# A change to a kernel

A Trainium2 kernel in raw Bass. Each change is traced through the code before it is run; then its result is given, and at the end why.

## The inputs

From the reference program:

~~~python
D_MODEL = 1024
BATCH = 1
SEQ = 2048
DEPTH = 1
CHUNK = 64
D_MIX = D_MODEL
ATTN_WIDTH = D_MIX // 2
HEAD_DIM = 64
N_HEADS = ATTN_WIDTH // HEAD_DIM
N_KV_HEADS = 2
GQA_GROUP = N_HEADS // N_KV_HEADS
WINDOW = 128
WINDOW_CHUNKS = WINDOW // CHUNK
ROPE_THETA = 500000.0
ROPE_DIM = HEAD_DIM // 4
POOL_WIDTH = D_MIX - ATTN_WIDTH
POOL_WINDOWS = (2, 4, 8, 16)
POOL_GROUP = POOL_WIDTH // len(POOL_WINDOWS)
KV_WIDTH = N_KV_HEADS * HEAD_DIM
IN_COLS = ATTN_WIDTH + 2 * KV_WIDTH + POOL_WIDTH
N_EXPERTS = 128
EXPERT_DIM = 256
TOP_K = 8
N_EXPERT_GROUPS = 8
TOPK_GROUPS = 4
ROUTED_SCALE = 2.5
SHARED_DIM = EXPERT_DIM
EXPERT_BLOCK = 128
EPS = 1e-6
N_MOD = 6
kernel_name = "hybrid_swa_sink_pool_moe_adaln_block"
_drawn_inputs = setup_inputs
def setup_inputs(seed: int = 0) -> dict:
    key = jax.random.key(seed)
    ks = jax.random.split(key, 24)
    nrm = lambda k, shape, s: jax.random.normal(k, shape, jnp.float32) * s
    L, D, E, F = DEPTH, D_MODEL, N_EXPERTS, EXPERT_DIM
    x = nrm(ks[0], (BATCH, SEQ, D), 1.0)
    c = nrm(ks[1], (BATCH, D), 1.0)
    offs = jax.random.randint(ks[2], (BATCH, 1), 0, 4096, dtype=jnp.int32)
    positions = (offs + jnp.arange(SEQ, dtype=jnp.int32)[None, :]).astype(jnp.int32)
    return {
        "x": x,
        "c": c,
        "positions": positions,
        "ada_w": nrm(ks[3], (L, D, N_MOD * D), 0.5 * D ** -0.5),
        "ada_b": nrm(ks[4], (L, N_MOD * D), 0.02),
        "norm1_g": 1.0 + nrm(ks[5], (L, D), 0.02),
        "w_in": nrm(ks[6], (L, D, IN_COLS), D ** -0.5),
        "attn_sinks": nrm(ks[7], (L, N_HEADS), 0.5),
        "pool_w": nrm(ks[8], (L, len(POOL_WINDOWS), POOL_GROUP, POOL_GROUP), POOL_GROUP ** -0.5),
        "pool_scale": 1.0 + nrm(ks[9], (L, POOL_WIDTH), 0.1),
        "w_out": nrm(ks[10], (L, D_MIX, D), D_MIX ** -0.5),
        "norm2_g": 1.0 + nrm(ks[11], (L, D), 0.02),
        "w_router": nrm(ks[12], (L, D, E), D ** -0.5),
        "router_bias": nrm(ks[13], (L, E), 0.01),
        "w_gate_e": nrm(ks[14], (L, E, D, F), D ** -0.5),
        "w_up_e": nrm(ks[15], (L, E, D, F), D ** -0.5),
        "w_down_e": nrm(ks[16], (L, E, F, D), F ** -0.5),
        "w_sh_gate": nrm(ks[17], (L, D, SHARED_DIM), D ** -0.5),
        "w_sh_up": nrm(ks[18], (L, D, SHARED_DIM), D ** -0.5),
        "w_sh_down": nrm(ks[19], (L, SHARED_DIM, D), SHARED_DIM ** -0.5),
        "final_g": 1.0 + nrm(ks[20], (D,), 0.02),
    }
def setup_inputs(seed=0):
    import zlib
    import numpy as np
    out = dict(_drawn_inputs(seed))
    spreads = {}
    factors = {'norm1_g': 3.485, 'attn_sinks': 200.0, 'final_g': 26.835}
    for name, (base, spread) in spreads.items():
        noise = np.random.default_rng([zlib.crc32(name.encode()), seed]).standard_normal(out[name].shape)
        drawn = base * np.exp(spread * noise) if base else spread * noise
        out[name] = __import__('jax').numpy.asarray(drawn.astype(out[name].dtype))
    for name, factor in factors.items():
        out[name] = (out[name] * factor).astype(out[name].dtype)
    return out
~~~

## The kernel

This version passes the check below. Parts that the changes do not touch are left out, as marked.

~~~python
import concourse.bass as bass
from concourse import mybir
from contextlib import ExitStack
import numpy as np
P = 128
T = 2048
D = 1024
KD = D // P
NT = T // P
HD = 64
NH = 8
QW = NH * HD
KVW = 2 * HD
PW = 512
NPG = 4
POOL_WINDOWS = (2, 4, 8, 16)
IN = QW + 2 * KVW + PW
ROT = 16
E = 128
F = 256
TOPK = 8
NG = 8
GE = E // NG
TOPG = 4
ROUTED_SCALE = 2.5
EPS = 1e-6
PAD = 2 * T + P
EW = 6144
SLOTS = 4
UNROLL = 8
AHEAD = 4
ACT_PER_TILE = 7
DVE_PER_TILE = 42
SUB = 64
RPE = T // SUB
NUNIT = 256
MINU = E // 2
MAXU = (T * TOPK // SUB + E) // 2
NTABS = 7
GUW = 4096
HALF = 2048
PIECE = 1024
MAGIC = 12582912.0
NEG = -1e30
COLS = dict(ident=P, band0=NPG * P, band=NPG * P, bandp=NPG * P, tri=P, iota=P, base=P,
            sub=4, half=1, inv=ROT, iotag=NG, tok=NT)
AT = {}
# ... lines 48 to 51 left out
NCONST = _n
def constants():
    c = np.zeros((P, NCONST), np.float32)
    def put(name, a):
        at, w = AT[name]
        c[:, at:at + w] = np.broadcast_to(a, (P, w))
# ... lines 58 to 81 left out
    def __init__(self, eng, sem):
        self.eng, self.sem, self.base, self.n = eng, sem, 0, 0
    def link(self, ins):
        ins.then_inc(self.sem, 1)
        self.n += 1
        self.wait()
    def mark(self, ins):
        ins.then_inc(self.sem, 1)
        self.n += 1
    def wait(self):
        self.eng.wait_ge(self.sem, self.base + self.n)
def build(nc, A, out):
    f32, i32, u32, bf16 = mybir.dt.float32, mybir.dt.int32, mybir.dt.uint32, mybir.dt.bfloat16
    ALU, ACT, AX = mybir.AluOpType, mybir.ActivationFunctionType, mybir.AxisListType
    ctx = ExitStack()
    ctx.enter_context(nc.allow_non_contiguous_dma(reason="a few small vectors, columns of 4 bytes"))
    with ctx:
        def sb(name, shape, dt=f32):
            return ctx.enter_context(nc.sbuf_tensor(name, shape, dt))
        def sem(name):
            return ctx.enter_context(nc.semaphore(name))
        h2_tab = nc.dram_tensor("h2_tab", [T, D], f32).ap()
        acc_tab = nc.dram_tensor("acc_tab", [2 * T + P, D], f32).ap()
        rec_tab = nc.dram_tensor("rec_tab", [E * T + P, 2], i32).ap()
        hT_tab = nc.dram_tensor("hT_tab", [T, D], f32).ap()
        rec_sub = rec_tab.rearrange("(b r) a -> b (r a)", r=SUB)
        cst = sb("cst", [P, NCONST])
        def C(name):
            at, w = AT[name]
            return cst[:, at:at + w]
        ident = C("ident")
        f32r = mybir.dt.float32r
        arena = sb("arena", [P, 48000])
# ... lines 115 to 126 left out
        S = arena[:, 33792:48000]
        cut = [0]
        def take(*shape):
            n = int(np.prod(shape))
            a = S[:, cut[0]:cut[0] + n]
            cut[0] += n
            if len(shape) == 2:
                a = a.rearrange("p (a b) -> p a b", a=shape[0])
            return a
# ... lines 136 to 139 left out
        PT = sc
# ... lines 141 to 169 left out
        NPC = 5
        PCW = 4 * 512
        NPIECE = 3 * KD
# ... lines 173 to 179 left out
        smallc = sb("smallc", [P, 256])
        col = lambda n, w=1: smallc[:, n:n + w]
        ssq1, v1, l1, y1, t1, r1 = (col(n) for n in range(6))
        ssq2, v2, l2, y2, t2, r2 = (col(n) for n in range(6, 12))
# ... lines 184 to 197 left out
        tab = cst[0:1, AT["band0"][0]:AT["band0"][0] + NTABS * P].bitcast(i32)
        nu_i = sb("nu_i", [1, 1], i32)
        rec = sb("rec", [P, UNROLL, 2], i32)
        rec_last = sb("rec_last", [P, 2], i32)
        PB = ctx.enter_context(nc.psum_tensor("PB", [P, 8, 512], f32))
        B = [PB[:, n, :] for n in range(8)]
        names = """c_wt c_cst c_pos c_pc0 c_pc1 c_pc2 c_pc3 c_pc4 c_win0 c_win1 c_win2 c_win3 c_small c_vec c_rest c_bias c_wo0 c_wo1 settled a_wi v_wi v_fold v_xl z_pool z_fill z_rec z_dve
            p_pc p_bc p_xT p_sc p_rk p_proj p_bd p_h2T p_PT p_rt p_pv p_py p_qkT p_wo
            a_c a_trig a_xT a_exp a_qk a_u a_h2T a_PT a_rt a_v a_aT a_qkT a_sq1 a_y1 a_sq2 a_y2 a_ch
            v_cb v_sum v_bc v_trig v_wo v_x1 v_sub v_v1 v_v2 v_h2 v_P v_rank v_recs v_rope v_mx v_PT v_yT v_mask v_xn v_ch v_c16
            s_xin s_xres st_x1 st_h2 st_hT st_rec
            sh_x0 sh_x1 sh_x2 sh_x3 sh_gu sh_eg sh_h sh_hp sh_hT sh_y sh_ys sh_st
            e_off e_row e_tab e_rec e_rf e_rT v_rec v_rec_last
            w_g w_u w_d v_cg a_cd xg_r0 xg_r1 xg_r2 xg_r3 xg_used gu_done eg_done h_ready hT_p hT_a xgT_a xgT_v y_done y_v added
            f_ib0 f_ib1 f_ib2 f_ib3 f_ib4 f_add f_in0 f_in1 f_in2 f_in3 f_in4 f_sq f_v f_ln f_y f_out f_st f_g f_go f_ch""".split()
        s = {n: sem(n) for n in names}
        def W8(eng, name, val):
            if isinstance(val, int) and val <= 0:
                return
            eng.wait_ge(s[name], val)
        def settle(eng):
            eng.sem_inc(s["settled"], 1)
        def ok(j):
            return not isinstance(j, int) or 0 <= j < NT
        def tiles(eng, step, chain=None, per_tile=0, between={}):
            for i in range(-2, 2):
                step(i)
                if i in between:
                    between[i]()
            if chain:
                n0 = chain.n
            with eng.Fori(2, 14) as i:
                if chain:
                    chain.base, chain.n = eng.snap(i * per_tile + (n0 - 2 * per_tile)), 0
                step(i)
                if chain:
                    assert chain.n == per_tile, ("per tile", chain.n)
            if chain:
                chain.base, chain.n = 0, n0 + 12 * per_tile
            for i in range(14, 18):
                step(i)
                if i in between:
                    between[i]()
        def rows(table, i):
            return table[bass.ds(i * P, P), :]
        def over(name, width, at, dt=f32):
            return nc.alloc_sbuf_tensor_at(name, [P, width], dt, offset=arena_at + 4 * at)
        RING = arena[:, 0:SLOTS * EW]
        WBG = [arena[:, 24576 + n * GUW:24576 + (n + 1) * GUW].rearrange("p (a k n) -> p k a n", a=2, k=KD) for n in range(2)]
        WBGf = [arena[:, 24576 + n * GUW:24576 + (n + 1) * GUW] for n in range(2)]
        WBD = arena[:, 32768:34816]
# ... lines 249 to 255 left out
        RF = arena[:, 25600:26112].bitcast(i32).rearrange("p (c r a) -> p c r a", c=4, a=2)
        RFf = arena[:, 25600:26112].rearrange("p (c r a) -> p c r a", c=4, a=2)
        RK = arena[:, 26112:26624].rearrange("p (k n r) -> p k n r", k=2, n=2)
        RI = over("RI", 2 * NUNIT, 47488, i32)
        RW = over("RW", NUNIT, 47232)
        SHS = 2
        shw = arena[:, SHS * EW:(SHS + 1) * EW]
        xTs = [arena[:, 18432 + n * D:18432 + (n + 1) * D].rearrange("p (k n) -> p k n", k=KD) for n in range(4)]
        egs, hbs = arena[:, 45824:46080], arena[:, 46080:46336]
        hTs = [arena[:, 45312 + n * F:45312 + (n + 1) * F].rearrange("p (k n) -> p k n", k=2) for n in range(2)]
        yss = [arena[:, 22528:23552], arena[:, 23552:24576]]
        FG = arena[:, 43904:44928]
        WRAW = over("WRAW", KD * IN, KD * IN)
        WI = over("WI", 2 * KD * IN, 0, f32r)
        w_hi, w_lo = (WI[:, n * KD * IN:(n + 1) * KD * IN].rearrange("p (k n) -> p k n", k=KD) for n in range(2))
        XT = over("XT", 2 * D, 34816, f32r)
# ... lines 272 to 280 left out
        def _(sp):
# ... lines 282 to 288 left out
            def piece(m):
                q, k = m // KD, m % KD
                W8(sp, "p_pc", m - NPC + 1)
                sp.dma_start(pieces[m % NPC], ada_w[k][:, PCW * q:PCW * (q + 1)]).then_inc(s[f"c_pc{m % NPC}"], 16)
# ... lines 293 to 329 left out
            sp.dma_start(w_rt, A["w_router"][0].rearrange("(p k) n -> p k n", p=P)).then_inc(s["c_rest"], 16)
            def step(i):
                if ok(i + 2) and not (isinstance(i, int) and i <= 0):
                    W8(sp, "p_xT", i + 2)
# ... lines 334 to 346 left out
            def gate_up(n, e):
                at = n * EW
                g = A["w_sh_gate"][0:1] if e is None else A["w_gate_e"][0, bass.ds(e, 1)]
                u = A["w_sh_up"][0:1] if e is None else A["w_up_e"][0, bass.ds(e, 1)]
                sp.dma_start(RING[:, at:at + HALF], g.rearrange("a (p k) n -> p (a k n)", p=P)).then_inc(s["w_g"], 16)
                sp.dma_start(RING[:, at + HALF:at + GUW], u.rearrange("a (p k) n -> p (a k n)", p=P)).then_inc(s["w_u"], 16)
            def down(n, e):
                at = n * EW + GUW
                d = A["w_sh_down"][0:1] if e is None else A["w_down_e"][0, bass.ds(e, 1)]
                sp.dma_start(RING[:, at:at + HALF], d.rearrange("a (p k) n -> p (a k n)", p=P)).then_inc(s["w_d"], 16)
            def gate_up_after(n, e):
                sp.wait_ge(s["w_g"], 16 * e + 16)
                sp.wait_ge(s["w_u"], 16 * e + 16)
                gate_up(n, e)
            def down_after(n, e):
                sp.wait_ge(s["w_d"], 16 * e + 16)
                down(n, e)
            def shared_rows(j):
                sp.wait_ge(s["st_hT"], 16 * (j + 1))
                sp.dma_start(xTs[j % 4].rearrange("p k n -> p (k n)"), hT_tab[j * P:(j + 1) * P, :]).then_inc(s[f"sh_x{j % 4}"], 16)
            def first_rows():
                sp.wait_ge(s["v_xn"], NT)
                for j in range(4):
                    shared_rows(j)
            def shared_weights():
                sp.wait_ge(s["p_proj"], NT)
                gate_up(SHS, None)
                down(SHS, None)
            tiles(sp, step, between={NT - 2: shared_weights, NT - 1: first_rows})
            gate_up_after(0, 0)
            down_after(0, 0)
            for j in range(NT):
                if j + 4 < NT:
                    sp.wait_ge(s["sh_gu"], j + 1)
                    shared_rows(j + 4)
# ... lines 382 to 394 left out
            def freed(sem, u):
                sp.wait_ge(s[sem], u)
                settle(sp)
            def last_unit(e):
                at = tab[0:1, 6 * P + e:6 * P + e + 1] if isinstance(e, int) else tab[0:1, bass.ds(e + 6 * P, 1)]
                return sp.value_load(at, min_val=1, max_val=MAXU)
# ... lines 401 to 448 left out
        def _(g):
# ... lines 450 to 453 left out
            for n in range(2):
                g.dma_start(acc_tab[2 * T + n:2 * T + n + 1, :], zeros).then_inc(s["added"], 16)
            def step(i):
                if ok(i - 2):
                    W8(g, "v_recs", i - 1)
                    settle(g)
                    for j in range(TOPK):
                        g.indirect_dma_start(rec_tab, bass.IndirectOffsetOnAxis(ap=posi[:, j:j + 1], axis=0),
                                             recs[:, j, :].bitcast(i32), None).then_inc(s["st_rec"], 16)
            g.wait_ge(s["z_fill"], 80)
            tiles(g, step)
            def gather(n):
                settle(g)
                g.indirect_dma_start(xg[n % AHEAD], None, h2_tab,
                                     bass.IndirectOffsetOnAxis(ap=rec[:, n % UNROLL, 0:1], axis=0),
                                     bounds_check=T - 1, oob_is_err=False).then_inc(s[f"xg_r{n % AHEAD}"], 16)
# ... lines 470 to 509 left out
        def _(act):
            ch = Chain(act, s["a_ch"])
            A_ = nc.scalar.activation
# ... lines 513 to 517 left out
            def w_in_high():
                for k in range(KD):
                    act.wait_ge(s[f"c_win{k // 2}"], 16)
                    nc.scalar.copy(WI[:, k * IN:(k + 1) * IN], WRAW[:, k * IN:(k + 1) * IN]).then_inc(s["a_wi"], 1)
            def step(i):
# ... lines 523 to 526 left out
                if ok(i - 1):
# ... lines 528 to 530 left out
                    W8(act, "v_v2", i)
                    ch.link(A_(l2, v2, ACT.Ln))
                    A_(y2, l2, ACT.Exp, scale=-0.5).then_inc(s["a_y2"], 1)
                if ok(i):
# ... lines 535 to 537 left out
                if ok(i + 2):
                    W8(act, "s_xin", 16 * i + 48)
                    ch.link(A_(sq, xin, ACT.Square, accum_out=ssq1))
                    act.sem_inc(s["a_sq1"], 1)
                    W8(act, "v_v1", i + 3)
                    ch.link(A_(l1, v1, ACT.Ln))
                    A_(y1, l1, ACT.Exp, scale=-0.5).then_inc(s["a_y1"], 1)
                if ok(i + 1):
# ... lines 546 to 548 left out
                    if ok(i):
                        W8(act, "p_bd", i + 1)
                        ch.link(A_(uP, uC, ACT.Copy))
                    A_(uC[:, 0:256], B[5][:, 256:512], ACT.Copy)
                    A_(uC[:, 256:512], B[6][:, 0:256], ACT.Copy).then_inc(s["a_u"], 1)
                if ok(i - 1):
                    if isinstance(i, int) and i == NT:
                        shared_silu(0)
                    W8(act, "p_h2T", i)
                    W8(act, "st_hT", 16 * (i - 1))
                    A_(h2T[:, 0:4, :], B[2].rearrange("p (a b) -> p a b", a=4), ACT.Copy)
                    A_(h2T[:, 4:8, :], B[3].rearrange("p (a b) -> p a b", a=4), ACT.Copy).then_inc(s["a_h2T"], 1)
                if ok(i):
                    W8(act, "p_PT", i + 1)
                    A_(PT[:, 0:4, :], B[0].rearrange("p (a b) -> p a b", a=4), ACT.Copy).then_inc(s["a_PT"], 1)
                if ok(i - 1):
                    if isinstance(i, int) and i == NT:
                        shared_hidden(0)
                        shared_silu(1)
                    W8(act, "p_rt", i)
                    W8(act, "v_mask", i - 1)
                    A_(scores, B[6][:, 0:E], ACT.Exp, scale=-1.0).then_inc(s["a_rt"], 1)
                if ok(i):
                    W8(act, "p_pv", i + 1)
                    A_(mixT[:, 0:4, :], B[0].rearrange("p (a b) -> p a b", a=4), ACT.Copy).then_inc(s["a_aT"], 1)
                if ok(i + 1):
                    if ok(i):
                        ch.link(A_(vE[HD:P, :], vC[HD:P, :], ACT.Copy))
                    A_(vE[0:HD, :], B[5][0:HD, P:2 * P], ACT.Copy)
                    A_(vC, B[5][:, P:2 * P], ACT.Copy).then_inc(s["a_v"], 1)
                if ok(i + 1):
                    W8(act, "p_qkT", i + 2)
                    A_(qT, B[6].rearrange("p (a b) -> p a b", a=4), ACT.Copy)
                    if ok(i):
                        ch.link(A_(kb[:, HD:P], kb[:, 3 * HD:4 * HD], ACT.Copy))
                    A_(kb[:, P:2 * P], B[7][:, 0:P], ACT.Copy)
                    A_(kb[:, 0:HD], B[7][:, 0:HD], ACT.Copy).then_inc(s["a_qkT"], 1)
            def shared_silu(j):
                act.wait_ge(s["sh_gu"], j + 1)
                W8(act, "sh_h", j)
                A_(egs, B[0 if j % 2 else 7][:, 0:F], ACT.Silu).then_inc(s["sh_eg"], 1)
            def shared_hidden(j):
                act.wait_ge(s["sh_hp"], j + 1)
                W8(act, "sh_y", j - 1)
                A_(hTs[j % 2], B[1][:, (j % 2) * F:(j % 2 + 1) * F].rearrange("p (a b) -> p a b", a=2), ACT.Copy).then_inc(s["sh_hT"], 1)
            act.wait_ge(s["v_wo"], 1)
            tiles(act, step, ch, ACT_PER_TILE, between={-2: w_in_high})
            for j in range(2, NT):
                shared_hidden(j - 1)
                shared_silu(j)
            shared_hidden(NT - 1)
            act.wait_ge(s["e_tab"], 1)
            nu = act.value_load(nu_i[0:1, 0:1], min_val=MINU, max_val=MAXU)
            def silu():
                A_(eg, B[7][:, 0:F], ACT.Silu).then_inc(s["eg_done"], 1)
            def rows_upper():
                A_(xTm[:, 0:4, :], B[2].rearrange("p (a b) -> p a b", a=4), ACT.Copy).then_inc(s["xgT_a"], 1)
            def hidden_T():
                A_(hT, B[6][:, 0:F].rearrange("p (a b) -> p a b", a=2), ACT.Copy).then_inc(s["hT_a"], 1)
            def down_copy(at):
                nc.scalar.copy(WBD, RING[:, bass.ds(act.snap(at + GUW), HALF)]).then_inc(s["a_cd"], 1)
# ... lines 610 to 650 left out
        def _(v):
            ch = Chain(v, s["v_ch"])
            V = nc.vector
# ... lines 654 to 677 left out
            LIM = 3.1415925
# ... lines 679 to 690 left out
            def modulation(q, acc, banks, dst):
# ... lines 692 to 694 left out
                for j in range(4):
# ... lines 696 to 698 left out
                    if scale:
                        v.wait_ge(s["c_small"], 32 if q else 16)
                        V.scalar_tensor_tensor(out=part, in0=banks[j % len(banks)], scalar=1.0, in1=part, op0=ALU.add, op1=ALU.mult).then_inc(s["v_bc"], 1)
                    else:
                        V.tensor_copy(part, banks[j % len(banks)]).then_inc(s["v_bc"], 1)
            modulation(0, B[0], (B[1], B[2], B[3], B[4]), ((B1, False), (A1, True)))
            def w_in_low():
                for k in range(KD):
                    v.wait_ge(s["a_wi"], k + 1)
                    hi, lo = (WI[:, n * KD * IN + k * IN:n * KD * IN + (k + 1) * IN] for n in range(2))
                    V.tensor_tensor(lo, WRAW[:, k * IN:(k + 1) * IN], hi.bitcast(f32), ALU.subtract).then_inc(s["v_wi"], 1)
            def second_third():
                modulation(1, B[0], (B[1], B[0]), ((G1, False), (B2, False)))
                v.wait_ge(s["z_fill"], 80)
                v.wait_ge(s["added"], 32)
            def rstd_begin(ssq, vv, ready, n):
                W8(v, ready[0], n)
                V.tensor_scalar(vv, ssq, 1.0 / D, EPS, ALU.mult, ALU.add).then_inc(s[ready[1]], 1)
            def rstd_end(vv, y, t, r, ready, got, n):
                W8(v, got, n)
                W8(v, ready, n)
                link(V.tensor_tensor(t, y, y, ALU.mult))
                link(V.tensor_tensor(t, t, vv, ALU.mult))
                link(V.tensor_scalar(t, t, -0.5, 1.5, ALU.mult, ALU.add))
                link(V.tensor_tensor(r, t, y, ALU.mult))
            def shared_gated(j):
                v.wait_ge(s["sh_eg"], j + 1)
                W8(v, "sh_hp", j)
                V.tensor_tensor(hbs.rearrange("t (k p) -> t p k", k=2), egs.rearrange("t (p k) -> t p k", k=2),
                                B[0 if j % 2 else 7][:, F:2 * F].rearrange("t (p k) -> t p k", k=2), ALU.mult).then_inc(s["sh_h"], 1)
            def shared_out(j):
                v.wait_ge(s["sh_y"], j + 1)
                W8(v, "sh_st", 16 * (j - 1))
                V.tensor_tensor(yss[j % 2][:, 0:512], B[4], G2[:, 0:512], ALU.mult)
                V.tensor_tensor(yss[j % 2][:, 512:1024], B[5], G2[:, 512:1024], ALU.mult).then_inc(s["sh_ys"], 1)
            def shared(j):
                shared_gated(j)
                shared_out(j - 1)
            def step(i):
                last_tile = isinstance(i, int) and i == NT
                if ok(i - 1):
                    W8(v, "p_wo", i)
                    W8(v, "s_xres", 16 * i)
                    V.tensor_tensor(x1[:, 0:512], B[4], xres[:, 0:512], ALU.add)
                    V.tensor_tensor(x1[:, 512:1024], B[5], xres[:, 512:1024], ALU.add).then_inc(s["v_x1"], 1)
                if ok(i + 1):
                    W8(v, "a_xT", i + 2)
# ... lines 746 to 763 left out
                if ok(i - 2):
# ... lines 765 to 768 left out
                    V.tensor_copy(recs[:, :, 1], s8)
                    tk = toki[:, bass.ds(i - 2, 1)] if not isinstance(i, int) else toki[:, i - 2:i - 1]
                    V.tensor_copy(recs[:, :, 0].bitcast(i32), tk.to_broadcast([P, TOPK])).then_inc(s["v_recs"], 1)
                if ok(i - 1):
                    rstd_end(v2, y2, t2, r2, "v_v2", "a_y2", i)
                    W8(v, "v_x1", i)
                    W8(v, "st_h2", 16 * (i - 1))
                    W8(v, "p_h2T", i - 1)
                    link(V.scalar_tensor_tensor(out=tmpf, in0=x1, scalar=r2, in1=A2, op0=ALU.mult, op1=ALU.mult))
                    V.tensor_tensor(h2.rearrange("t (k p) -> t p k", k=KD), tmpf.rearrange("t (p k) -> t p k", k=KD),
                                    B2.rearrange("t (p k) -> t p k", k=KD), ALU.add).then_inc(s["v_h2"], 1)
                if ok(i + 2):
                    rstd_begin(ssq1, v1, ("a_sq1", "v_v1"), i + 3)
                if ok(i):
                    W8(v, "a_exp", i + 1)
                    link(V.tensor_reduce(sden, sc, AX.X, ALU.add))
                    link(V.tensor_tensor(sden, sden, sexp, ALU.add))
                    link(V.reciprocal(sinv, sden))
# ... lines 787 to 790 left out
                if ok(i + 1):
                    W8(v, "a_qk", i + 2)
                    W8(v, "a_trig", 1)
                    cosv = trig[:, 0, bass.ds(i + 1, 1), :] if not isinstance(i, int) else trig[:, 0, i + 1:i + 2, :]
                    sinv_ = trig[:, 1, bass.ds(i + 1, 1), :] if not isinstance(i, int) else trig[:, 1, i + 1:i + 2, :]
                    V.tensor_tensor(ropeA, qk[:, :, 0:ROT], cosv.to_broadcast([P, NH + 2, ROT]), ALU.mult)
                    V.tensor_tensor(ropeB[:, :, 0:8], qk[:, :, 8:16], sinv_[:, :, 0:8].to_broadcast([P, NH + 2, 8]), ALU.mult)
# ... lines 798 to 805 left out
                if ok(i + 2):
                    rstd_end(v1, y1, t1, r1, "v_v1", "a_y1", i + 3)
                    W8(v, "p_xT", i + 2)
                    link(V.scalar_tensor_tensor(out=xn, in0=xin, scalar=r1, in1=A1, op0=ALU.mult, op1=ALU.mult))
                    V.tensor_tensor(xn, xn, B1, ALU.add).then_inc(s["v_xn"], 1)
                if last_tile:
                    shared_gated(0)
                    shared(1)
                if ok(i - 1):
                    W8(v, "a_rt", i)
                    W8(v, "c_rest", 32)
                    link(V.tensor_scalar_add(scores, scores, 1.0))
                    link(V.reciprocal(scores, scores))
                    link(V.tensor_tensor(choice, scores, rbias[:, :], ALU.add))
                    settle(v)
# ... lines 821 to 833 left out
                    link(V.tensor_scalar(gneg, gm, -1.0, 1e30, ALU.add, ALU.mult))
                    cv = choice.rearrange("p (g n) -> p g n", g=NG)
                    link(V.tensor_tensor(cv, cv, gm.unsqueeze(2).to_broadcast([P, NG, GE]), ALU.mult))
                    link(V.tensor_tensor(cv, cv, gneg.unsqueeze(2).to_broadcast([P, NG, GE]), ALU.add))
                    settle(v)
                    if last_tile:
                        shared(2)
                    link(V.max(m8, choice))
                    settle(v)
                    V.max_index(ei[:, :], m8, choice)
                    settle(v)
                    link(V.match_replace(repl, m8, choice, -3e38))
                    W8(v, "p_rk", i - 1)
# ... lines 847 to 855 left out
                    v.sem_inc(s["v_mask"], 1)
            def last_third():
                modulation(2, B[2], (B[3], B[2]), ((A2, True), (G2, False)))
                v.wait_ge(s["c_wt"], 32)
                v.wait_ge(s["c_wo0"], 32)
                for k in range(4):
                    V.tensor_tensor(w_out[:, k, :], w_out[:, k, :], G1, ALU.mult).then_inc(s["v_fold"], 1)
                v.wait_ge(s["c_wo1"], 16)
                for k in range(4, KD):
                    V.scalar_tensor_tensor(out=w_out[:, k, :], in0=w_out[:, k, :], scalar=pscale[:, k - 4:k - 3], in1=G1, op0=ALU.mult, op1=ALU.mult).then_inc(s["v_fold"], 1)
            tiles(v, step, ch, DVE_PER_TILE, between={-2: w_in_low, -1: second_third, 0: last_third, NT: lambda: shared(3)})
            shared(4)
            cnt, nsub, cum, le = rk, scores, choice, repl
            link(V.tensor_tensor(cnt, base, C("base"), ALU.subtract))
            link(V.tensor_scalar(nsub, cnt, 1.0 / SUB, 63.0 / 128, ALU.mult, ALU.add))
            link(V.tensor_scalar(nsub, nsub, MAGIC, None, ALU.add))
            link(V.tensor_scalar(nsub, nsub, -MAGIC, 1.0, ALU.add, ALU.max))
            link(V.memset(sg[:, 0:E], 1.0))
# ... lines 874 to 877 left out
                V.tensor_reduce(slot[:, n:n + 1], le, AX.X, ALU.add)
                link(V.tensor_tensor(sg[:, 0:E], le, cum, ALU.mult))
                link(V.tensor_reduce(first[:, n:n + 1], sg[:, 0:E], AX.X, ALU.max))
            link(V.tensor_tensor(first, C("sub"), first, ALU.subtract))
            link(V.scalar_tensor_tensor(out=first, in0=slot, scalar=float(RPE), in1=first, op0=ALU.mult, op1=ALU.add))
            V.tensor_scalar(recb[:, :], first, float(E * RPE), None, ALU.min).then_inc(s["e_off"], 1)
            shared(5)
            link(V.tensor_scalar(lc, slot, float(E - 1), None, ALU.min))
            link(V.tensor_scalar(lq, lc, 0.25, -0.375, ALU.mult, ALU.add))
            link(V.tensor_scalar(lq, lq, MAGIC, None, ALU.add))
            link(V.tensor_scalar(lq, lq, -MAGIC, -4.0, ALU.add, ALU.mult))
            link(V.tensor_tensor(lq, lq, lc, ALU.add))
            V.tensor_scalar(offf[:, 0:4], lq, float(EW), None, ALU.mult)
# ... lines 891 to 894 left out
            link(V.tensor_scalar(last, last, MAGIC, None, ALU.add))
            V.tensor_scalar(offf[:, 6:7], last, -MAGIC, None, ALU.add)
            link(V.tensor_scalar(units, cum[:, E - 1:E], 0.5, 0.25, ALU.mult, ALU.add))
            link(V.tensor_scalar(units, units, MAGIC, None, ALU.add))
            link(V.tensor_scalar(units, units, -MAGIC, None, ALU.add))
            V.tensor_copy(nu_i[:, :], units[0:1, :]).then_inc(s["e_off"], 1)
            shared(6)
            shared(7)
            v.wait_ge(s["e_row"], 1)
            V.tensor_copy(tab[:, 0:512], B[6][0:1, :])
            V.tensor_copy(tab[:, 512:512 + 3 * P], B[3][0:1, 0:3 * P]).then_inc(s["e_tab"], 1)
            shared(8)
            shared(9)
            shared(10)
            v.wait_ge(s["e_rec"], 64)
            for h in range(2):
                hs = slice(h * SUB, (h + 1) * SUB)
                V.tensor_copy(RK[:, 0, :, hs], RF[:, 2 * h:2 * h + 2, :, 0])
                last_ = V.tensor_copy(RK[:, 1, :, hs], RFf[:, 2 * h:2 * h + 2, :, 1])
            last_.then_inc(s["e_rf"], 1)
            shared(11)
            v.wait_ge(s["e_rT"], 1)
            V.tensor_copy(RI[:, 0:NUNIT], B[2][:, 0:NUNIT])
# ... lines 918 to 924 left out
            def gu_copy(n, u):
                at = v.value_load(tab[0:1, 2 * P + u:2 * P + u + 1] if isinstance(u, int) else tab[0:1, bass.ds(u + 2 * P, 1)], min_val=0, max_val=(SLOTS - 1) * EW)
                need = v.value_load(tab[0:1, 4 * P + u:4 * P + u + 1] if isinstance(u, int) else tab[0:1, bass.ds(u + 4 * P, 1)], min_val=32, max_val=16 * (E + 1))
                v.wait_ge(s["w_g"], need)
                settle(v)
                v.wait_ge(s["w_u"], need)
                settle(v)
                V.tensor_copy(WBGf[n % 2], RING[:, bass.ds(at, GUW)]).then_inc(s["v_cg"], 1)
            def rows_lower():
                V.tensor_copy(xTm[:, 4:8, :], B[3].rearrange("p (a b) -> p a b", a=4)).then_inc(s["xgT_v"], 1)
            def gated():
                V.tensor_tensor(hb.rearrange("t (k p) -> t p k", k=2), eg.rearrange("t (p k) -> t p k", k=2),
                                B[7][:, F:2 * F].rearrange("t (p k) -> t p k", k=2), ALU.mult).then_inc(s["h_ready"], 1)
# ... lines 938 to 978 left out
            def add(n):
                lo, hi = groups[n]
                v.wait_ge(s[f"f_in{n}"], 16)
                v.wait_ge(s[f"f_ib{n}"], 16)
                for t in range(lo, hi):
                    V.tensor_tensor(fa[:, t, :], fa[:, t, :], fb[:, t, :], ALU.add).then_inc(s["f_add"], 1)
# ... lines 985 to 1004 left out
        def _(pe):
            mm, tr = nc.tensor.matmul, nc.tensor.transpose
            pe.wait_ge(s["v_cb"], 1)
            def piece(m, bank):
                k = m % KD
                pe.wait_ge(s[f"c_pc{m % NPC}"], 16 * (m // NPC + 1))
                for j in range(4):
                    last = mm(bank[32 * j:32 * j + 32, :], cb[:, k, 32 * j:32 * j + 32], pieces[m % NPC][:, 512 * j:512 * (j + 1)],
                              start=(k == 0), stop=(k == KD - 1))
                last.then_inc(s["p_pc"], 1)
            def spread(q, banks):
                pe.wait_ge(s["v_sum"], q + 1)
                for j in range(4):
                    if len(banks) < 4 and j >= 2:
                        pe.wait_ge(s["v_bc"], 4 * q + j - 1)
                    mm(banks[j % len(banks)], ident[:, 32 * j:32 * j + 1].to_broadcast([P, P]), mod_b[:, q],
                       start=True, stop=True).then_inc(s["p_bc"], 1)
            for m in range(KD):
                piece(m, B[0])
            pe.wait_ge(s["c_cst"], 16)
            spread(0, (B[1], B[2], B[3], B[4]))
            def between_products(i, n):
                if i == -1:
                    for m in ((8, 9, 10, 11), (12, 13), (14, 15))[n]:
                        piece(m, B[0])
                if i == 0:
                    for m in ((16, 17, 18, 19, 20), (21, 22), (23,))[n]:
                        piece(m, B[2])
            gu_view = lambda w: w.rearrange("p (a n) -> p a n", a=2)[:, :, 0:F]
            def shared_gate_up(j, ks):
                bank = B[0 if j % 2 else 7]
                for k in ks:
                    last = mm(bank, xTs[j % 4][:, k, :], gu_view(arena[:, SHS * EW + k * F:SHS * EW + k * F + GUW]), start=(k == 0), stop=(k == KD - 1))
                return last
            def shared_begin(j):
                pe.wait_ge(s[f"sh_x{j % 4}"], 16 * (j // 4 + 1))
                W8(pe, "sh_h", j - 1)
                shared_gate_up(j, range(0, KD // 2))
            def shared_hidden(j):
                pe.wait_ge(s["sh_h"], j + 1)
                for k in range(2):
                    last = tr(B[1][:, (j % 2) * F + k * P:(j % 2) * F + (k + 1) * P], hbs[:, k * P:(k + 1) * P], ident)
                last.then_inc(s["sh_hp"], 1)
            def shared_end(j):
                shared_gate_up(j, range(KD // 2, KD)).then_inc(s["sh_gu"], 1)
            def shared_down(j):
                pe.wait_ge(s["sh_hT"], j + 1)
                W8(pe, "sh_ys", j)
                for c in range(2):
                    for k in range(2):
                        at = SHS * EW + GUW + k * D + c * 512
                        last = mm(B[4 + c], hTs[j % 2][:, k, :], arena[:, at:at + 512], start=(k == 0), stop=(k == 1))
                last.then_inc(s["sh_y"], 1)
            def shared(j):
                shared_begin(j)
                if j:
                    shared_hidden(j - 1)
                shared_end(j)
                if j:
                    shared_down(j - 1)
            def shared_first():
                pe.wait_ge(s["w_g"], 16)
                pe.wait_ge(s["w_u"], 16)
                pe.wait_ge(s["w_d"], 16)
                shared(0)
            def shared_next():
                shared(2)
                shared(3)
            def transposes(banks, src, name):
                for k in range(KD):
                    last = tr(B[banks[k // 4]][:, (k % 4) * P:(k % 4 + 1) * P], src[:, k * P:(k + 1) * P], ident)
                last.then_inc(s[name], 1)
            def step(i):
                if ok(i + 1):
                    if isinstance(i, int) and i in (-1, 1):
                        pe.wait_ge(s["v_bc"], 4 if i < 0 else 12)
                    W8(pe, "v_xn", i + 2)
                    transposes((2, 3), xn, "p_xT")
                if ok(i):
                    W8(pe, "a_qkT", i + 1)
                    if isinstance(i, int) and i == 0:
                        pe.wait_ge(s["v_bc"], 8)
                    settle(pe)
# ... lines 1088 to 1108 left out
                if ok(i + 1):
                    W8(pe, "a_xT", i + 2)
                    W8(pe, "v_x1", i)
                    if isinstance(i, int) and i == -1:
                        pe.wait_ge(s["v_wi"], KD)
                    for n, w in ((0, 512), (1, 512), (2, 256)):
# ... lines 1115 to 1122 left out
                        for k in range(KD):
                            last = mm(B[4 + n][:, 0:w], xl[:, k, :], w_hi[:, k, cs], start=False, stop=(k == KD - 1))
                        if n == 2:
                            last.then_inc(s["p_proj"], 1)
                        if isinstance(i, int):
                            between_products(i, n)
                if ok(i - 1):
                    W8(pe, "v_h2", i)
                    transposes((2, 3), h2, "p_h2T")
                if ok(i):
                    W8(pe, "v_P", i + 1)
                    for h in range(NH):
                        last = tr(B[h // 4][:, (h % 4) * P:(h % 4 + 1) * P], sc[:, h, :], ident)
                    last.then_inc(s["p_PT"], 1)
                    W8(pe, "v_mx", i + 1)
                    W8(pe, "c_wt", 32)
                    for g_ in range(NPG):
                        last = mm(B[7][:, g_ * P:(g_ + 1) * P], poolw[:, g_, :], mx[:, g_, :], start=True, stop=True)
                    last.then_inc(s["p_py"], 1)
                if ok(i - 1):
                    if isinstance(i, int) and i == NT:
                        shared(1)
                    W8(pe, "a_h2T", i)
                    W8(pe, "c_rest", 32)
                    if ok(i + 1):
                        W8(pe, "a_u", i + 2)
                    W8(pe, "v_rank", i - 1)
                    for k in range(KD):
                        last = mm(B[6][:, 0:E], h2T[:, k, :], w_rt[:, k, :], start=(k == 0), stop=(k == KD - 1))
                    last.then_inc(s["p_rt"], 1)
                if ok(i):
# ... lines 1154 to 1156 left out
                    O = B[0].rearrange("p (a b) -> p a b", a=4)
# ... lines 1158 to 1172 left out
                if ok(i):
                    W8(pe, "v_yT", i + 1)
                    if ok(i + 1):
                        W8(pe, "a_qk", i + 2)
                        W8(pe, "a_u", i + 2)
                    first = isinstance(i, int) and i == 0
                    if first:
                        spread(2, (B[3], B[2]))
                    ks = (0, 1, 2, 3, 4, 5, 6, 7) if first else (4, 5, 6, 7, 0, 1, 2, 3)
                    for n in range(2):
                        if n == 1 and ok(i + 1):
                            W8(pe, "a_v", i + 2)
                        for k in ks:
                            if n == 0 and k == 0:
                                W8(pe, "a_aT", i + 1)
                            if n == 0 and first:
                                W8(pe, "v_fold", k + 1)
                            last = mm(B[4 + n], mixT[:, k, :], w_out[:, k, n * 512:(n + 1) * 512], start=(k == ks[0]), stop=(k == ks[-1]))
                    last.then_inc(s["p_wo"], 1)
            pe.wait_ge(s["v_wo"], 1)
            tiles(pe, step, between={-1: lambda: spread(1, (B[1], B[0])), NT - 1: shared_first, NT: shared_next})
            for j in range(4, 8):
                shared(j)
            pe.wait_ge(s["e_off"], 2)
            for c in range(NTABS):
                row = mm(B[6 if c < 4 else 3][0:1, (c % 4) * P:(c % 4 + 1) * P], offf[:, c:c + 1], ident, start=True, stop=True)
            row.then_inc(s["e_row"], 1)
            for j in range(8, 12):
                shared(j)
            pe.wait_ge(s["e_rf"], 1)
            for k in range(2):
                for n in range(2):
                    last = tr(B[2][:, (2 * k + n) * P:(2 * k + n + 1) * P], RK[:, k, n, :], ident)
            last.then_inc(s["e_rT"], 1)
            for j in range(12, NT):
                shared(j)
            shared_hidden(NT - 1)
            pe.wait_ge(s["v_rec"], 1)
            pe.wait_ge(s["xg_r0"], 16)
# ... lines 1212 to 1215 left out
            def gate_up(n, wa):
                for k in range(KD):
                    mm(B[7][0:SUB, :], xTm[:, k, 0:SUB], wa(k), start=(k == 0), stop=(k == KD - 1))
                    last = mm(B[7][SUB:P, :], xTm[:, k, SUB:P], WBG[n % 2][:, k], start=(k == 0), stop=(k == KD - 1))
                last.then_inc(s["gu_done"], 1)
            def down(c, wa):
                for k in range(2):
                    mm(B[4 + c][0:SUB, :], hT[:, k, 0:SUB], wa(k), start=(k == 0), stop=(k == 1))
                    last = mm(B[4 + c][SUB:P, :], hT[:, k, SUB:P], WBD[:, k * D + c * 512:k * D + (c + 1) * 512], start=(k == 0), stop=(k == 1))
                return last
            def hidden_T():
                for k in range(2):
                    last = tr(B[6][:, k * P:(k + 1) * P], hb[:, k * P:(k + 1) * P], ident)
                return last
# ... lines 1230 to 1271 left out
_INS = ["x", "c", "positions", "ada_w", "ada_b", "norm1_g", "w_in", "attn_sinks", "pool_w", "pool_scale", "w_out",
        "norm2_g", "w_router", "router_bias", "w_gate_e", "w_up_e", "w_down_e", "w_sh_gate", "w_sh_up", "w_sh_down",
        "final_g"]
def kernel(**inputs):
# ... lines 1276 to 1282 left out
    for name in _INS + ["consts"]:
        a = arrays[f"in_{name}"]
        aps[name] = nc.dram_tensor(f"in_{name}", a.shape, mybir.dt.from_np(a.dtype), kind="ExternalInput").ap()
    o = nc.dram_tensor("out_0", (T, D), mybir.dt.float32, kind="ExternalOutput").ap()
# ... lines 1287 to 1290 left out
~~~

## The check

Each version is built for the chip and then run in the instruction-level simulator with its race detector on. The run must end, and the outputs must be finite and agree with the reference within bounds. A version can fail by a data race, a semaphore race, a deadlock, NaN or inf, wrong values, a read of memory that it has not written, or a refusal by the build. The simulator fills memory that was never written with NaN and refuses most reads of bytes that still belong to an earlier tile. The race detector takes semaphore waits and drains, with what follows from them, as order. Queue order serves between TensorE's matmuls and transposes, except in the row-tile case below; on another engine it does not order a compute instruction's write after an earlier compute instruction's read, whatever the distance. It also counts as data races, when nothing orders them, two engines on one PSUM bank and 32-partition quadrant, reads included; two matmuls from different row tiles of one tiling mode into one bank and quadrant; and two Pool instructions in which different Q7 cores both read or both write the same 16 partitions, the cores being counted from each operand's start partition. A wait on an engine's compute instruction covers its earlier compute instructions. Most reads of SBUF or PSUM bytes last written under another tensor's name are refused, padding included.

## Change 1, to the kernel above

~~~diff
--- before.py
+++ after.py
@@ -201,6 +201,8 @@
         rec_last = sb("rec_last", [P, 2], i32)
         PB = ctx.enter_context(nc.psum_tensor("PB", [P, 8, 512], f32))
         B = [PB[:, n, :] for n in range(8)]
+        def shared_bank(j):
+            return B[5] if j == 0 else B[0 if j % 2 else 7]
         names = """c_wt c_cst c_pos c_pc0 c_pc1 c_pc2 c_pc3 c_pc4 c_win0 c_win1 c_win2 c_win3 c_small c_vec c_rest c_bias c_wo0 c_wo1 settled a_wi v_wi v_fold v_xl z_pool z_fill z_rec z_dve
             p_pc p_bc p_xT p_sc p_rk p_proj p_bd p_h2T p_PT p_rt p_pv p_py p_qkT p_wo
             a_c a_trig a_xT a_exp a_qk a_u a_h2T a_PT a_rt a_v a_aT a_qkT a_sq1 a_y1 a_sq2 a_y2 a_ch
@@ -261,8 +263,8 @@
         SHS = 2
         shw = arena[:, SHS * EW:(SHS + 1) * EW]
         xTs = [arena[:, 18432 + n * D:18432 + (n + 1) * D].rearrange("p (k n) -> p k n", k=KD) for n in range(4)]
-        egs, hbs = arena[:, 45824:46080], arena[:, 46080:46336]
-        hTs = [arena[:, 45312 + n * F:45312 + (n + 1) * F].rearrange("p (k n) -> p k n", k=2) for n in range(2)]
+        egs, hbs = arena[:, 45312:45568], arena[:, 45568:45824]
+        hTs = [arena[:, 46208 + n * F:46208 + (n + 1) * F].rearrange("p (k n) -> p k n", k=2) for n in range(2)]
         yss = [arena[:, 22528:23552], arena[:, 23552:24576]]
         FG = arena[:, 43904:44928]
         WRAW = over("WRAW", KD * IN, KD * IN)
@@ -371,8 +373,9 @@
             def shared_weights():
                 sp.wait_ge(s["p_proj"], NT)
                 gate_up(SHS, None)
+                first_rows()
                 down(SHS, None)
-            tiles(sp, step, between={NT - 2: shared_weights, NT - 1: first_rows})
+            tiles(sp, step, between={NT - 2: shared_weights})
             gate_up_after(0, 0)
             down_after(0, 0)
             for j in range(NT):
@@ -552,8 +555,12 @@
                     A_(uC[:, 0:256], B[5][:, 256:512], ACT.Copy)
                     A_(uC[:, 256:512], B[6][:, 0:256], ACT.Copy).then_inc(s["a_u"], 1)
                 if ok(i - 1):
+                    if isinstance(i, int) and i == NT - 1:
+                        shared_silu(0)
                     if isinstance(i, int) and i == NT:
-                        shared_silu(0)
+                        for j in range(2):
+                            shared_hidden(j)
+                            shared_silu(j + 1)
                     W8(act, "p_h2T", i)
                     W8(act, "st_hT", 16 * (i - 1))
                     A_(h2T[:, 0:4, :], B[2].rearrange("p (a b) -> p a b", a=4), ACT.Copy)
@@ -563,8 +570,8 @@
                     A_(PT[:, 0:4, :], B[0].rearrange("p (a b) -> p a b", a=4), ACT.Copy).then_inc(s["a_PT"], 1)
                 if ok(i - 1):
                     if isinstance(i, int) and i == NT:
-                        shared_hidden(0)
-                        shared_silu(1)
+                        shared_hidden(2)
+                        shared_silu(3)
                     W8(act, "p_rt", i)
                     W8(act, "v_mask", i - 1)
                     A_(scores, B[6][:, 0:E], ACT.Exp, scale=-1.0).then_inc(s["a_rt"], 1)
@@ -586,14 +593,14 @@
             def shared_silu(j):
                 act.wait_ge(s["sh_gu"], j + 1)
                 W8(act, "sh_h", j)
-                A_(egs, B[0 if j % 2 else 7][:, 0:F], ACT.Silu).then_inc(s["sh_eg"], 1)
+                A_(egs, shared_bank(j)[:, 0:F], ACT.Silu).then_inc(s["sh_eg"], 1)
             def shared_hidden(j):
                 act.wait_ge(s["sh_hp"], j + 1)
                 W8(act, "sh_y", j - 1)
                 A_(hTs[j % 2], B[1][:, (j % 2) * F:(j % 2 + 1) * F].rearrange("p (a b) -> p a b", a=2), ACT.Copy).then_inc(s["sh_hT"], 1)
             act.wait_ge(s["v_wo"], 1)
             tiles(act, step, ch, ACT_PER_TILE, between={-2: w_in_high})
-            for j in range(2, NT):
+            for j in range(4, NT):
                 shared_hidden(j - 1)
                 shared_silu(j)
             shared_hidden(NT - 1)
@@ -725,7 +732,7 @@
                 v.wait_ge(s["sh_eg"], j + 1)
                 W8(v, "sh_hp", j)
                 V.tensor_tensor(hbs.rearrange("t (k p) -> t p k", k=2), egs.rearrange("t (p k) -> t p k", k=2),
-                                B[0 if j % 2 else 7][:, F:2 * F].rearrange("t (p k) -> t p k", k=2), ALU.mult).then_inc(s["sh_h"], 1)
+                                shared_bank(j)[:, F:2 * F].rearrange("t (p k) -> t p k", k=2), ALU.mult).then_inc(s["sh_h"], 1)
             def shared_out(j):
                 v.wait_ge(s["sh_y"], j + 1)
                 W8(v, "sh_st", 16 * (j - 1))
@@ -777,6 +784,8 @@
                     link(V.scalar_tensor_tensor(out=tmpf, in0=x1, scalar=r2, in1=A2, op0=ALU.mult, op1=ALU.mult))
                     V.tensor_tensor(h2.rearrange("t (k p) -> t p k", k=KD), tmpf.rearrange("t (p k) -> t p k", k=KD),
                                     B2.rearrange("t (p k) -> t p k", k=KD), ALU.add).then_inc(s["v_h2"], 1)
+                if isinstance(i, int) and i == NT - 1:
+                    shared_gated(0)
                 if ok(i + 2):
                     rstd_begin(ssq1, v1, ("a_sq1", "v_v1"), i + 3)
                 if ok(i):
@@ -809,8 +818,9 @@
                     link(V.scalar_tensor_tensor(out=xn, in0=xin, scalar=r1, in1=A1, op0=ALU.mult, op1=ALU.mult))
                     V.tensor_tensor(xn, xn, B1, ALU.add).then_inc(s["v_xn"], 1)
                 if last_tile:
-                    shared_gated(0)
                     shared(1)
+                    shared(2)
+                    shared(3)
                 if ok(i - 1):
                     W8(v, "a_rt", i)
                     W8(v, "c_rest", 32)
@@ -837,7 +847,7 @@
                     link(V.tensor_tensor(cv, cv, gneg.unsqueeze(2).to_broadcast([P, NG, GE]), ALU.add))
                     settle(v)
                     if last_tile:
-                        shared(2)
+                        shared(4)
                     link(V.max(m8, choice))
                     settle(v)
                     V.max_index(ei[:, :], m8, choice)
@@ -863,8 +873,8 @@
                 v.wait_ge(s["c_wo1"], 16)
                 for k in range(4, KD):
                     V.scalar_tensor_tensor(out=w_out[:, k, :], in0=w_out[:, k, :], scalar=pscale[:, k - 4:k - 3], in1=G1, op0=ALU.mult, op1=ALU.mult).then_inc(s["v_fold"], 1)
-            tiles(v, step, ch, DVE_PER_TILE, between={-2: w_in_low, -1: second_third, 0: last_third, NT: lambda: shared(3)})
-            shared(4)
+            tiles(v, step, ch, DVE_PER_TILE, between={-2: w_in_low, -1: second_third, 0: last_third, NT: lambda: shared(5)})
+            shared(6)
             cnt, nsub, cum, le = rk, scores, choice, repl
             link(V.tensor_tensor(cnt, base, C("base"), ALU.subtract))
             link(V.tensor_scalar(nsub, cnt, 1.0 / SUB, 63.0 / 128, ALU.mult, ALU.add))
@@ -881,7 +891,7 @@
             link(V.tensor_tensor(first, C("sub"), first, ALU.subtract))
             link(V.scalar_tensor_tensor(out=first, in0=slot, scalar=float(RPE), in1=first, op0=ALU.mult, op1=ALU.add))
             V.tensor_scalar(recb[:, :], first, float(E * RPE), None, ALU.min).then_inc(s["e_off"], 1)
-            shared(5)
+            shared(7)
             link(V.tensor_scalar(lc, slot, float(E - 1), None, ALU.min))
             link(V.tensor_scalar(lq, lc, 0.25, -0.375, ALU.mult, ALU.add))
             link(V.tensor_scalar(lq, lq, MAGIC, None, ALU.add))
@@ -898,12 +908,10 @@
             link(V.tensor_scalar(units, units, MAGIC, None, ALU.add))
             link(V.tensor_scalar(units, units, -MAGIC, None, ALU.add))
             V.tensor_copy(nu_i[:, :], units[0:1, :]).then_inc(s["e_off"], 1)
-            shared(6)
-            shared(7)
+            shared(8)
             v.wait_ge(s["e_row"], 1)
             V.tensor_copy(tab[:, 0:512], B[6][0:1, :])
             V.tensor_copy(tab[:, 512:512 + 3 * P], B[3][0:1, 0:3 * P]).then_inc(s["e_tab"], 1)
-            shared(8)
             shared(9)
             shared(10)
             v.wait_ge(s["e_rec"], 64)
@@ -1032,7 +1040,7 @@
                         piece(m, B[2])
             gu_view = lambda w: w.rearrange("p (a n) -> p a n", a=2)[:, :, 0:F]
             def shared_gate_up(j, ks):
-                bank = B[0 if j % 2 else 7]
+                bank = shared_bank(j)
                 for k in ks:
                     last = mm(bank, xTs[j % 4][:, k, :], gu_view(arena[:, SHS * EW + k * F:SHS * EW + k * F + GUW]), start=(k == 0), stop=(k == KD - 1))
                 return last
@@ -1050,6 +1058,7 @@
             def shared_down(j):
                 pe.wait_ge(s["sh_hT"], j + 1)
                 W8(pe, "sh_ys", j)
+                W8(pe, "v_x1", NT)
                 for c in range(2):
                     for k in range(2):
                         at = SHS * EW + GUW + k * D + c * 512
@@ -1065,11 +1074,14 @@
             def shared_first():
                 pe.wait_ge(s["w_g"], 16)
                 pe.wait_ge(s["w_u"], 16)
+                pe.wait_ge(s["v_x1"], NT - 1)
+                shared(0)
+            def shared_second():
                 pe.wait_ge(s["w_d"], 16)
-                shared(0)
+                shared(1)
             def shared_next():
-                shared(2)
-                shared(3)
+                shared(4)
+                shared(5)
             def transposes(banks, src, name):
                 for k in range(KD):
                     last = tr(B[banks[k // 4]][:, (k % 4) * P:(k % 4 + 1) * P], src[:, k * P:(k + 1) * P], ident)
@@ -1126,6 +1138,10 @@
                             last.then_inc(s["p_proj"], 1)
                         if isinstance(i, int):
                             between_products(i, n)
+                if isinstance(i, int) and i == NT - 1:
+                    shared_first()
+                if isinstance(i, int) and i == NT:
+                    shared(2)
                 if ok(i - 1):
                     W8(pe, "v_h2", i)
                     transposes((2, 3), h2, "p_h2T")
@@ -1141,7 +1157,7 @@
                     last.then_inc(s["p_py"], 1)
                 if ok(i - 1):
                     if isinstance(i, int) and i == NT:
-                        shared(1)
+                        shared(3)
                     W8(pe, "a_h2T", i)
                     W8(pe, "c_rest", 32)
                     if ok(i + 1):
@@ -1182,6 +1198,8 @@
                     for n in range(2):
                         if n == 1 and ok(i + 1):
                             W8(pe, "a_v", i + 2)
+                        if n == 1 and isinstance(i, int) and i == NT - 1:
+                            W8(pe, "sh_h", 1)
                         for k in ks:
                             if n == 0 and k == 0:
                                 W8(pe, "a_aT", i + 1)
@@ -1190,14 +1208,14 @@
                             last = mm(B[4 + n], mixT[:, k, :], w_out[:, k, n * 512:(n + 1) * 512], start=(k == ks[0]), stop=(k == ks[-1]))
                     last.then_inc(s["p_wo"], 1)
             pe.wait_ge(s["v_wo"], 1)
-            tiles(pe, step, between={-1: lambda: spread(1, (B[1], B[0])), NT - 1: shared_first, NT: shared_next})
-            for j in range(4, 8):
+            tiles(pe, step, between={-1: lambda: spread(1, (B[1], B[0])), NT - 1: shared_second, NT: shared_next})
+            for j in range(6, 9):
                 shared(j)
             pe.wait_ge(s["e_off"], 2)
             for c in range(NTABS):
                 row = mm(B[6 if c < 4 else 3][0:1, (c % 4) * P:(c % 4 + 1) * P], offf[:, c:c + 1], ident, start=True, stop=True)
             row.then_inc(s["e_row"], 1)
-            for j in range(8, 12):
+            for j in range(9, 12):
                 shared(j)
             pe.wait_ge(s["e_rf"], 1)
             for k in range(2):
~~~

### Trace

1. The hunks in order.
- A helper `shared_bank(j)` is added: B[5] for j=0, else B[0] for odd j and B[7] for even j.
- `egs`/`hbs` move to arena 45312:45568 and 45568:45824, `hTs` to 46208:46720.
- SP: `first_rows` moves inside `shared_weights`, between the gate/up and the down loads, after step 14.
- ACT: `shared_silu(0)` moves to step 15. Step 16 runs hidden 0, silu 1, hidden 1, silu 2, and later hidden 2, silu 3. The tail starts at 4.
- DVE: gated(0) is in step 15, shared(1..3) and shared(4) in step 16, shared(5) after it, then 6, 7, 8.
- PE: gate/up of 0 is in step 15, shared(1) after it, 2 and 3 in step 16, 4 and 5 after it, 6..8 before the tables, 9..11 after. New waits are on `v_x1` and `sh_h`.

2. SP loads. `sp.wait_ge(s["p_proj"], NT)` is met by PE step 14, which projects tile 15. KD*IN = 8*1280 = 10240, so WI and WRAW end at word 20480. Slot 2 (12288..18432) and the first half of `xTs` (18432..22528) lie under them, and the same wait precedes both loads. The rest, 20480..22528, is guarded as before by `v_xn >= 16`, which DVE reaches in step 13 (i+2=15). `shared_rows(0..3)` needs `st_hT` 16..64. Each h2T copy waits `st_hT >= 16*(i-1)`, so these stores do not overlap on the semaphore and a partial count cannot stand for a complete one. `w_d` is awaited in `shared_second` before the first down.

3. Is B[5] free for gate/up of tile 0? Its last matmul was the w_out product of tile 14 (step 14), preceded by waits `a_qk` 16, `a_u` 16 and `a_v` 16, so the projection of tile 15 had been read out. DVE then reads B[4], B[5] in step 15 and increments `v_x1` to 15. `pe.wait_ge(s["v_x1"], NT - 1)` is 15, which covers both halves.

4. Does the step 15 w_out product overwrite B[5] too soon? It writes B[4+n]; before n=1 stands `W8(pe, "sh_h", 1)`. `sh_h` 1 is gated(0), which waited on `sh_eg` 1, the Silu. Both readers of B[5] are therefore complete before the write.

5. Can step 15 lock? PE stands at `shared_first` needing `v_x1` 15, the first thing DVE does in step 15, and the DMA counts of step 2. ACT waits `sh_gu` 1 before `p_h2T`; DVE waits `sh_eg` 1 after posting `v_h2` 15. PE's chain to `sh_gu` 1 does not include `v_h2` 15, since the transposes follow `shared_first`. ACT before the Silu needs `v_v2` 15 and the scores, issued earlier. The chain goes PE, ACT, DVE and back to the `sh_h` wait without a loop.

6. `shared_second` is shared(1). B[0]: PE waited `a_aT` 16 in the product of step 15, so the attention copy is done. `shared_hidden(0)` has `sh_h` 1 and writes B[1][0:256]. B[1] held P transposes of heads 4..7; the wait for their copy is among the left-out lines 1154 to 1156. `shared_down(0)` waits `sh_hT` 1 and `v_x1` 16, the latter covering tile 15's reads of B[4], B[5]. `sh_hT` 1 comes from ACT step 16, after its `v_v2` 16 and `a_y2` 16.

7. Does ACT's `v_v2` 16 need PE step 16, which now lies behind `shared_down(0)`? DVE step 16 posts `v_x1` first; the statistics call for x1 is in the left-out lines 746 to 763, ahead of the printed `if ok(i-2):` block that fills the records. If the rank result of tile 14 were awaited before that call, this would be a cycle. The printed lines show no such wait there, and it is not guessed at.

8. Step 16 by hand, PE after shared(1). shared(2): `sh_x2`, `sh_h` 1, gate/up into B[7] (tile 15's pool read is behind `v_yT` 16). `shared_hidden(1)` needs `sh_h` 2, which is DVE gated(1) after `v_h2` 16. `sh_gu` 3 follows; down(1) needs `sh_hT` 2 (ACT hidden(1), first group) and `sh_ys` 1 (DVE out(0)). ACT's order hidden 0, silu 1, hidden 1, silu 2 needs `sh_hp` 1, `sh_gu` 2, `sh_hp` 2, `sh_gu` 3, each posted in that order. PE then does the h2 transposes with `v_h2` 16 already posted, ACT copies, hidden(2) and silu(3) pair with PE shared(3). DVE shared(3) closes with `sh_eg` 4 and `sh_y` 3.

9. `shared_out(2)` now waits `sh_st >= 16` inside step 16, before the router part. Can SP deliver it? SP must pass steps 16 and 17; these stores rest on `v_x1`, `v_h2` and `a_h2T`, all posted by then: `a_h2T` 16 comes right after shared(2) on PE. `gate_up_after(0, 0)` and `down_after(0, 0)` need only the shared weights. Iteration 0 has `sh_gu` 1 and `st_hT` 80. The store itself is in left-out lines 382 to 394; nothing printed ties it to the router of tile 15.

10. Router and later. PE goes from shared(3) to the router product, giving `a_rt` 16; DVE reaches shared(4), answered by `shared_next` after PE step 16, and ACT's tail from j=4 does hidden 3, silu 4. DVE shared(5) pairs with the second of `shared_next`; 6 and 7 pair with PE 6 and 7. PE shared(8) needs `sh_h` 8 and `sh_ys` 7, from DVE shared(7), before `e_off` 2. DVE posts `e_off` 2 and then does shared(8), already computed. `e_row` follows, then 9, 10, `e_rf`, 11. No index is skipped or doubled: DVE 0; 1, 2, 3; 4; 5; 6; 7; 8; 9; 10; 11.

11. Reuse of the moved buffers. `egs` j waits `sh_h` j; `hbs` j waits `sh_hp` j; `hTs` j waits `sh_y` j-1. B[1]: `shared_hidden(j)` follows `shared_down(j-1)`, which waited `sh_hT` j, so ACT is not still reading the bank when PE writes it. For the gate banks, `sh_h` j-1 covers bank j-2; at j=2 bank 7 has no earlier shared user, and B[5] for j=0 is covered by step 4. The new slices are in the same arena tensor, hence the same name, and the three do not overlap each other: 45312..45824 and 46208..46720.

12. What else lies in 45312..46720 at steps 15 and 16? The `take` sequence and the expert overlays are left out. RI and RW begin at 47232, FG ends at 44928; neither touches it. 45312:45824 took ACT writes in step 16 before the change and now takes them in step 15, and 46336:46720 is newly used. The swap of addresses goes with the earlier time, but the bytes' former owner is not printed.

13. Operand rules. B[5][:, 0:512] is one full fp32 bank; Silu reads fp32 PSUM. The DVE multiply has one PSUM input, within the PSUM page's limit of one in the Trainium skill. `ch` counts are unaffected, as the moved pieces make no `link` and are behind `isinstance(i, int)`, outside the `Fori`.

14. Weighing. The riskiest new access is PE writing gate/up of tile 0 into B[5] between two w_out products; it is closed by `pe.wait_ge(s["v_x1"], NT - 1)` before and `W8(pe, "sh_h", 1)` after. No printed line yields a fault. What remains is possible only: a liveness clash under the moved `egs`/`hbs`/`hTs` (race), then a cycle through unseen waits of step 16. The forecast is a pass.

Verdict before the run: it passes the check (chance of passing: 72 in 100).

### Result

The version passed the check. It also gave the right result on a Trainium2 chip.

## Why change 1 passed

A near version failed with a data race:

~~~text
PsumBankConflict: PSUM bank conflict (core 0): PE WRITE(PB) and the earlier DVE READ(PB) both use PSUM bank 5, partitions 0-31, and nothing orders them: the earlier instruction is DVE instruction #1112 and engine PE is only synchronized with DVE instructions through #1110.
Prior Instruction I-2804 : DVE TensorTensor out=[dt.float32@arena_set+40448:[[48000, 128], [1, 512]]] in=[dt.float32@PB_set+2560:[[4096, 128], [1, 512]], dt.float32@arena_set+40448:[[48000, 128], [1, 512]]] op=AluOpType.add  update:S[v_x1]++1
[cut]
~~~

From that version to this one:

~~~diff
--- before.py
+++ after.py
@@ -1075,4 +1075,5 @@
                 pe.wait_ge(s["w_g"], 16)
                 pe.wait_ge(s["w_u"], 16)
+                pe.wait_ge(s["v_x1"], NT - 1)
                 shared(0)
             def shared_second():
~~~

The weakest place is bank 5. In step 15, PE writes the gate/up product of tile 0 into `shared_bank(0)`, which is `B[5]`. The w_out product of tile 14 was left there, and DVE reads it with `V.tensor_tensor(x1[:, 512:1024], B[5], xres[:, 512:1024], ALU.add).then_inc(s["v_x1"], 1)`. The line that holds is `pe.wait_ge(s["v_x1"], NT - 1)`: count 15 is posted by that read.

The near version differs only by lacking this line. Its message names a DVE read of bank 5 (`PB_set+2560`, 5 × 512) that updates `v_x1`; PE was synchronized with DVE only through #1110, and the reader is #1112. The PE writer is cut from the message; it is likely the first matmul of `shared(0)`. The waits on `w_g`, `w_u` and `sh_x0` say nothing about that read.

The deciding rule stands in the check's statement and the PSUM page: two engines on one bank and quadrant need order. On the far side, `W8(pe, "sh_h", 1)` keeps the w_out product of tile 15 off `B[5]` until Silu and `shared_gated(0)` have read it (its removal: not run). `W8(pe, "v_x1", NT)` does the like for `shared_down(0)` (not run). Earlier, `B[0]`/`B[7]` were used, and PE's first shared write came after step 15.

The trace in hindsight. Step 3 decided it, naming the read and the wait that the near version shows to be needed; step 4 closes the other side.

Step 12 is false in "took ACT writes in step 16 before the change and now takes them in step 15" for 45568:45824: that is now `hbs`, written by DVE; of the two only 45312:45568 takes ACT writes in step 15. Before the change, too, of the shared work `shared_hidden(1)` was the first to write 45568:45824, and ACT ran it in its tail after the tiles, not in step 16.

Steps 6, 7, 9 and 12 rested on left-out lines, and step 2's remark on 20480..22528 too. The pass settles for the simulator the possible cycle of step 7, the store of step 9 and the possible clash over the bytes in step 12; it does not name their former owner.

To carry over. When work is moved earlier onto a PSUM bank that another engine still reads out, find the last reader's semaphore count and check that the writer waits for it, and that the bank's next regular writer waits for the moved work's readers.
